# A change to a kernel

A Trainium2 kernel in Tile. Each change is traced through the code before it is run; then its result is given, and at the end why.

## The inputs

From the reference program:

~~~python
D_MODEL = 2048
BATCH = 1
SEQ = 128
DEPTH = 1
DEC_BATCH = 1
DEC_SEQ = 256
PAST_LEN = 128
GRID_W = 64
N_HEADS_A = 16
HEAD_DIM_A = 64
WIDTH_A = N_HEADS_A * HEAD_DIM_A
NA_ROWS = 8
NA_COLS = 16
N_GROUPS_B = 8
GROUP_DIM_B = 128
WIDTH_B = N_GROUPS_B * GROUP_DIM_B
CHUNK = 128
MIX_WIDTH = WIDTH_A + WIDTH_B
IN_WIDTH = 3 * WIDTH_A + 2 * WIDTH_B
D_FF = 5632
N_MOD = 9
EPS = 1e-6
Q_BLOCK = 128
NEG_INF = -1e30
kernel_name = "hybrid_natten_gmlp_macaron_prefix_dit"
_first_inputs = setup_inputs
_narrow_inputs = setup_inputs
~~~

The reference program's inputs, by name, type and shape:

~~~text
x_prompt: float32 [1, 128, 2048]
x_sample: float32 [1, 256, 2048]
cache_k: float32 [1, 1, 128, 16, 64]
cache_v: float32 [1, 1, 128, 16, 64]
c: float32 [1, 2048]
c_ctx: float32 [2048]
w_ada: float32 [1, 2048, 18432]
b_ada: float32 [1, 18432]
ffn1_norm: float32 [1, 2048]
ffn1_w_gate: float32 [1, 2048, 5632]
ffn1_w_up: float32 [1, 2048, 5632]
ffn1_w_down: float32 [1, 5632, 2048]
mix_norm: float32 [1, 2048]
w_in: float32 [1, 2048, 5120]
rpb: float32 [1, 16, 15, 31]
gmlp_norm: float32 [1, 1024]
w_s: float32 [1, 8, 128, 128]
b_s: float32 [1, 8, 128]
out_norm_a: float32 [1, 1024]
out_norm_b: float32 [1, 1024]
w_out: float32 [1, 2048, 2048]
ffn2_norm: float32 [1, 2048]
ffn2_w_gate: float32 [1, 2048, 5632]
ffn2_w_up: float32 [1, 2048, 5632]
ffn2_w_down: float32 [1, 5632, 2048]
final_norm: float32 [2048]
~~~

## The kernel

This version passes the check below. Parts that the changes do not touch are left out, as marked.

~~~python
from collections import deque
from contextlib import ExitStack
import concourse.bass as bass
import concourse.tile as tile
from concourse import mybir
from concourse.masks import make_identity
F32 = mybir.dt.float32
F32R = mybir.dt.float32r
BF16 = mybir.dt.bfloat16
AF = mybir.ActivationFunctionType
ALU = mybir.AluOpType
AX = mybir.AxisListType
P = 128
D = 2048
KT = D // P
T = 384
TC = 128
FF = 5632
NFF = FF // P
NMOD = 9
HD = 64
CW = 512
CK = 4
NRAW = 4
NADA = 2
EPS = 1e-6
GRID_W = 64
WIN = 16
NEG = -1e30
QUARTERS = (6, 6, 6, 4)
G0 = QUARTERS[0]
SEGS = ((0, TC), (TC, T))
TS = T + 2
BLOCKS = ((0, 2), (2, 4), (4, 6), (6, 8), (8, 12), (12, 16))
ADA_UNITS = tuple(((0, k0, k1), (1, k0, k1)) for k0, k1 in BLOCKS) + (tuple((2, k, k + 4) for k in range(0, KT, 4)),)
ADA_AFTER = (1,) * 44
NSEL = 8
C_BADA = 0
C_G1 = C_BADA + NMOD * KT
C_GM = C_G1 + KT
C_G2 = C_GM + KT
C_GF = C_G2 + KT
C_NA = C_GF + KT
C_NB = C_NA + 8
C_NG = C_NB + 8
C_MASK = C_NG + 8
C_SEL = C_MASK + GRID_W
NPAR = C_SEL + NSEL
MIX_ORDER = (("qk", 0), ("v", 0), ("qk", 1), ("v", 1), ("qk", 2), ("qk", 3),
             ("vg", 0), ("u", 0), ("vg", 1), ("u", 1))
def stage_halves(st):
    k0, k1 = BLOCKS[st]
    pairs = [(g, k) for g in range(G0) for k in range(k0, k1)]
    return [pairs[i:i + 2] for i in range(0, len(pairs), 2)]
def plan():
    kinds, pieces = [], []
    wh = 0
    def take_a():
        pieces.append((len(kinds), None))
        kinds.append("A")
    def take_w():
        nonlocal wh
        if wh % 2 == 0:
            kinds.append("W")
            take_w.chunk = len(kinds) - 1
        pieces.append((take_w.chunk, wh % 2))
        wh += 1
    for _ in range(2 * BLOCKS[0][1]):
        take_a()
    for n in ADA_AFTER:
# ... lines 71 to 84 left out
class Kernel:
    def __init__(self, ctx, tc, a):
        self.ctx, self.tc, self.nc, self.a = ctx, tc, tc.nc, a
    def setup(self):
        tc, nc, ctx, a = self.tc, self.nc, self.ctx, self.a
        self.main = ctx.enter_context(tc.tile_pool(name="main", bufs=1))
        self.rot = ctx.enter_context(tc.tile_pool(name="rot", bufs=2))
        self.wp = ctx.enter_context(tc.tile_pool(name="wp", bufs=3))
        self.acc = ctx.enter_context(tc.tile_pool(name="acc", bufs=5, space=bass.MemoryType.PSUM))
        self.mp = ctx.enter_context(tc.tile_pool(name="mp", bufs=3, space=bass.MemoryType.PSUM))
        self.dram = ctx.enter_context(tc.tile_pool(name="spill", bufs=1, space=bass.MemoryType.DRAM))
        self.par = self.tile1([P, NPAR], "par")
        nc.sync.dma_start(out=self.par, in_=a["par"])
        self.ones = self.tile1([P, P], "ones")
        nc.vector.memset(self.ones, 1.0 / 1024.0)
# ... lines 100 to 102 left out
        nc.vector.memset(self.eps, EPS)
        xall = self.tile1([P, KT, T], "x")
        self.xall = xall
        self.x = [xall[:, k, :] for k in range(KT)]
        self.hh = self.tile1([P, KT, TS], "hh", F32R)
        self.hl = self.tile1([P, KT, TS], "hl", F32R)
        self.m = [self.tile1([P, KT, 2], f"m{j}") for j in range(NMOD)]
        self.s = self.tile1([P, KT, 2], "s")
        self.kinds, self.pieces = plan()
        self.order = {k: [i for i, x in enumerate(self.kinds) if x == k] for k in "WA"}
        self.issued = {"W": 0, "A": 0}
        self.freed = {"W": 0, "A": 0}
        self.next_split = 0
        self.pos = 0
        self.slot = 0
        self.at = {}
        self.late = True
        self.wide = False
        self.defer = deque()
        self.room = 0
        self.limit = {"W": len(self.kinds), "A": 2 * BLOCKS[0][1]}
        self.raw = {}
        self.split = {}
        self.bg = deque()
    def later(self, slot, fn):
        self.at.setdefault(max(slot, self.slot), []).append(fn)
    def tile1(self, shape, name, dt=F32):
        return self.main.tile(shape, dt, tag=name, name=name)
    def tmp(self, tag, shape=(P, T), pool=None, bufs=None):
        pool = pool or self.rot
        return pool.tile(list(shape), F32, tag=tag, name=tag, bufs=bufs)
    def bank(self, u=0):
        if u == 3 and self.wide:
            return self.misc()
        return self.acc.tile([P, CW], F32, tag="acc", name="acc")
    def misc(self):
        return self.mp.tile([P, CW], F32, tag="mp", name="mp")
    def pump(self):
        nc = self.nc
        room = {"W": self.room, "A": NADA}
        while True:
            can = [self.order[k][n] for k, n in self.issued.items()
                   if n < min(len(self.order[k]), self.freed[k] + room[k], self.limit[k])]
            if not can:
                return
            c = min(can)
            k = self.kinds[c]
            if k == "A":
                raw = self.start.tile([P, CK * CW], F32, tag="rawa", name="rawa", bufs=NADA)
                src = self.a["wada_s"][self.issued[k]]
            else:
                raw = self.wp.tile([P, CK * CW], F32, tag="raw", name="raw", bufs=NRAW)
                src = self.a["ws"][self.issued[k]]
            (nc.gpsimd if k == "A" and self.issued[k] >= 6 else nc.sync).dma_start(out=raw, in_=src)
            self.raw[c] = raw
            self.issued[k] += 1
    def ahead(self):
        nc = self.nc
        while len(self.split) < 3 and self.next_split < len(self.pieces):
            c, half = self.pieces[self.next_split]
            if half is not None:
                if c not in self.raw:
                    break
                src = self.raw[c][:, half * 1024:(half + 1) * 1024]
                hi = self.wp.tile([P, 1024], F32R, tag="whi", name="whi")
                lo = self.wp.tile([P, 1024], F32R, tag="wlo", name="wlo")
                nc.scalar.copy(hi, src)
                nc.vector.tensor_sub(lo, src, hi.bitcast(F32))
                self.split[self.next_split] = (hi, lo)
                if half == 1:
                    self.done(c)
            self.next_split += 1
    def done(self, c):
        del self.raw[c]
        self.freed[self.kinds[c]] += 1
        self.pump()
    def half(self):
        if not self.late or self.pos not in self.split:
            self.ahead()
        c, half = self.pieces[self.pos]
        assert half is not None
        parts = self.split.pop(self.pos)
        self.pos += 1
        for fn in self.at.pop(self.slot, ()):
            fn()
        self.slot += 1
        if self.bg:
            self.bg.popleft()()
        return parts
    def three(self, bank, wh, wl, xh, xl, first, last, n):
        nc = self.nc
        o, xh, xl = bank[:, :n], xh[:, :n], xl[:, :n]
        nc.tensor.matmul(o, lhsT=wl, rhs=xh, start=first, stop=False)
        nc.tensor.matmul(o, lhsT=wh, rhs=xl, start=False, stop=False)
        nc.tensor.matmul(o, lhsT=wh, rhs=xh, start=False, stop=last)
    def prod_w(self, banks, xs, kts, first, last, after=None, n=T):
        hi, lo = self.half()
        for u in range(4):
            for kk, kt in enumerate(kts):
                w0 = kk * CW + u * P
                self.three(banks[u], hi[:, w0:w0 + P], lo[:, w0:w0 + P], *xs(kt),
                           first and kk == 0, last and kk == 1, n)
            if last and after is not None:
                after(u)
    def prod_x(self, banks, xs, kts, first, last, after=None):
        nc = self.nc
        hi, lo = self.half()
        for tt in range(3):
            for kk, kt in enumerate(kts):
                wh, wl = hi[:, kk * CW:(kk + 1) * CW], lo[:, kk * CW:(kk + 1) * CW]
                xh, xl = xs(kt)
# ... lines 214 to 220 left out
    def h_of(self, kt):
        return self.hh[:, kt, :], self.hl[:, kt, :]
    def ada_rows(self):
        nc = self.nc
        ct = self.tmp("ct", (P, KT, 2), bufs=1)
        nc.sync.dma_start(out=ct, in_=self.a["cT"])
        self.csil = self.start.tile([P, KT, 30 + NSEL], F32, tag="csil", name="csil", bufs=1)
        nc.vector.memset(self.csil, 0.0)
        nc.scalar.activation(self.csil[:, :, NSEL - 2:NSEL], ct, AF.Silu)
    def ada_chunk(self):
        nc = self.nc
        c, half = self.pieces[self.pos]
        assert half is None
        self.pos += 1
        unit = self.units[0]
        n = self.ada_n
        self.ada_n += 1
        nk = unit[0][2] - unit[0][1]
        cols = nk * P
        part, kc = n // nk, n % nk
        if n == 0:
            self.ada_bank = self.misc()
        raw = self.raw[c]
        nsub = CK * CW // cols
        w0 = NSEL - 2 - 2 * part
        done = n == nk * len(unit) - 1
        for q in range(nsub):
            r = 32 * (q % 4)
            nc.tensor.matmul(self.ada_bank[r:r + 32, :cols], lhsT=self.csil[:, nsub * kc + q, w0:w0 + 32],
                             rhs=raw[:, q * cols:(q + 1) * cols], start=n == 0 and q < 4,
                             stop=done and q >= nsub - 4, tile_position=(0, r))
        self.done(c)
        if not done:
            return
        sb = self.start.tile([P, CW], F32, tag="adasb", name="adasb", bufs=1)
        nc.vector.tensor_copy(sb[:, :cols], self.ada_bank[:, :cols])
        self.units.popleft()
        self.ada_n = 0
        self.defer.append(lambda: self.ada_unit(sb, unit, nk))
    def ada_unit(self, sb, unit, nk):
        nc = self.nc
        o = self.misc()
        w = 2 * len(unit)
        sel = self.par[:, C_SEL:C_SEL + w]
        for i in range(nk):
            nc.tensor.matmul(o[:, w * i:w * (i + 1)], lhsT=sb[:, i * P:(i + 1) * P], rhs=sel,
                             start=True, stop=True)
        ov = o[:, 0:w * nk].rearrange("p (a b) -> p a b", b=w)
        for part, (j, k0, k1) in enumerate(unit):
            b = self.par[:, C_BADA + j * KT + k0:C_BADA + j * KT + k1]
            nc.vector.tensor_tensor(out=self.m[j][:, k0:k1, :], in0=ov[:, :, 2 * part:2 * part + 2],
                                    in1=b.rearrange("p (a b) -> p a b", b=1).to_broadcast([P, nk, 2]), op=ALU.add)
        if j == 1:
            self.scales(0, C_G1, k0, k1)
            if k1 == KT:
                self.make_h(self.rs, *range(k0, k1))
            else:
                self.shift_cols(k0, k1)
                self.make_raw(*range(k0, k1))
    def settle(self):
        while self.defer:
            self.defer.popleft()()
    def scales(self, j, cg, k0=0, k1=KT):
        nc = self.nc
        g = self.par[:, cg + k0:cg + k1]
        nc.vector.scalar_tensor_tensor(
            out=self.s[:, k0:k1, :], in0=self.m[j + 1][:, k0:k1, :], scalar=1.0,
            in1=g.rearrange("p (a b) -> p a b", b=1).to_broadcast([P, k1 - k0, 2]),
            op0=ALU.add, op1=ALU.mult)
        self.shift = self.m[j]
    def csb_load(self, kh, slot):
        nc = self.nc
        def load():
            self.csb = self.ada.tile([P, 2, 1024], F32, tag="csb", name="csb", bufs=1)
            src = self.a["crow"]
            nc.gpsimd.dma_start(out=self.csb, in_=bass.AP(tensor=src.tensor, offset=src.offset + kh * 1024,
                                                        ap=[[0, P], [D, 2], [1, 1024]]))
        def act():
            nc.scalar.activation(self.csb, self.csb, AF.Silu)
        self.later(slot, load)
        self.later(slot + 2, act)
    def ada_queue(self, seq):
        self.aq = list(seq)
        self.aq_dma = self.aq_done = 0
        self.aw = {}
        self.seen = {}
    def ada_pump(self):
        while self.aq_dma < min(self.aq_done + 3, len(self.aq)):
            j, kt, kh = self.aq[self.aq_dma]
            t = self.ada.tile([P, 1024], F32, tag="adaw", name="adaw", bufs=3)
            self.nc.gpsimd.dma_start(out=t, in_=self.a["wada_t"][j - 2, kt, kh])
            self.aw[self.aq_dma] = t
            self.aq_dma += 1
    def ada_tile(self):
        nc = self.nc
        if self.aq_done >= len(self.aq):
            return
        self.ada_pump()
        j, kt, kh = self.aq[self.aq_done]
        t = self.aw.pop(self.aq_done)
        for v in range(2):
            acc = self.m[j][:, kt, v:v + 1]
            init = acc if (j, kt) in self.seen else self.par[:, C_BADA + j * KT + kt:C_BADA + j * KT + kt + 1]
            scr = self.ada.tile([P, 1024], BF16, tag="scr", name="scr", bufs=1)
            nc.vector.tensor_tensor_reduce(out=scr, in0=t, in1=self.csb[:, v, :], scale=1.0, scalar=init,
                                           op0=ALU.mult, op1=ALU.add, accum_out=acc)
        self.seen[(j, kt)] = True
        self.aq_done += 1
    def half_gate(self, j):
        self.nc.vector.tensor_scalar_mul(self.m[j], self.m[j], 0.5)
    def square(self, src):
        sq = self.tmp("sq", (P, TS))[:, :T]
        self.nc.scalar.square(sq, src)
        return sq
    def square_in(self, ssq, src, first):
        if first:
            self.nc.scalar.square(ssq, src)
        else:
            sq = self.square(src)
            self.nc.vector.tensor_add(ssq, ssq, sq)
    def grown(self, kt, ssq, raw):
        if raw:
            self.raw_hi(kt)
        sq = ssq if kt == 0 else self.square(self.x[kt])
        if kt == 0:
            self.nc.scalar.square(ssq, self.x[kt])
        def rest():
            if raw:
                self.raw_lo(kt)
            if kt:
                self.nc.vector.tensor_add(ssq, ssq, sq)
        self.settle()
        self.defer.append(rest)
    def rstd(self, ssq, width):
        nc = self.nc
        b = self.misc()
        nc.tensor.matmul(b[:, :T], lhsT=self.ones, rhs=ssq, start=True, stop=True)
        f = 1024.0 / width
        y, t, rs = self.tmp("sq", (P, TS))[:, :T], self.tmp("t"), self.tmp("rs")
        nc.scalar.activation(y, b[:, :T], AF.Abs_reciprocal_sqrt, bias=self.eps, scale=f)
        nc.vector.tensor_mul(t, y, y)
        nc.vector.scalar_tensor_tensor(out=t, in0=b[:, :T], scalar=EPS / f, in1=t, op0=ALU.add, op1=ALU.mult)
        nc.vector.tensor_scalar(out=t, in0=t, scalar1=-0.5 * f, scalar2=1.5, op0=ALU.mult, op1=ALU.add)
        nc.vector.tensor_mul(rs, t, y)
        return rs
    def shift_cols(self, k0=0, k1=KT):
        nc = self.nc
        nc.scalar.copy(self.hh[:, k0:k1, T:TS], self.shift[:, k0:k1, :])
        nc.vector.tensor_sub(self.hl[:, k0:k1, T:TS], self.shift[:, k0:k1, :],
                             self.hh.bitcast(F32)[:, k0:k1, T:TS])
    def raw_hi(self, kt):
        nc = self.nc
        for v, (a, b) in enumerate(SEGS):
            nc.scalar.activation(self.hh[:, kt, a:b], self.x[kt][:, a:b], AF.Copy, scale=self.s[:, kt, v:v + 1])
    def raw_lo(self, kt):
        nc = self.nc
        for v, (a, b) in enumerate(SEGS):
            nc.vector.scalar_tensor_tensor(out=self.hl[:, kt, a:b], in0=self.x[kt][:, a:b],
                                           scalar=self.s[:, kt, v:v + 1], in1=self.hh.bitcast(F32)[:, kt, a:b],
                                           op0=ALU.mult, op1=ALU.subtract)
    def make_raw(self, *kts):
        for kt in kts:
            self.raw_hi(kt)
        for kt in kts:
            self.raw_lo(kt)
    def make_h(self, rs, *kts):
        nc = self.nc
        hf = self.hh.bitcast(F32)
        for k in range(0, len(kts), 2):
            pair = [(kt, self.tmp("t")) for kt in kts[k:k + 2]]
            for kt, t in pair:
                for v, (a, b) in enumerate(SEGS):
                    nc.vector.scalar_tensor_tensor(out=t[:, a:b], in0=self.x[kt][:, a:b],
                                                   scalar=self.s[:, kt, v:v + 1], in1=rs[:, a:b],
                                                   op0=ALU.mult, op1=ALU.mult)
            for kt, t in pair:
                for v, (a, b) in enumerate(SEGS):
                    nc.scalar.activation(self.hh[:, kt, a:b], t[:, a:b], AF.Identity,
                                         bias=self.shift[:, kt, v:v + 1])
            for kt, t in pair:
                for v, (a, b) in enumerate(SEGS):
                    nc.vector.scalar_tensor_tensor(out=self.hl[:, kt, a:b], in0=t[:, a:b],
                                                   scalar=self.shift[:, kt, v:v + 1], in1=hf[:, kt, a:b],
                                                   op0=ALU.add, op1=ALU.subtract)
    def raw_out(self, src, rs):
        nc = self.nc
        t = self.tmp("t")
        nc.vector.tensor_mul(t, src[:, :T], rs)
        c = self.tmp("c", (P, 2))
        nc.vector.tensor_copy(c, src[:, T:TS])
        return t, c
    def glu(self, gi, u, src, rs=None, c=None):
        nc = self.nc
        f = 2 * gi + u // 2
        t = src
        if rs is not None:
            t, c = self.raw_out(src, rs)
        if u % 2 == 0:
            self.sil = self.ffn.tile([P, T], F32, tag="sil", name="sil", bufs=2)
            if c is None:
                nc.scalar.activation(self.sil, t, AF.Silu)
                return
            for v, (a, b) in enumerate(SEGS):
                nc.scalar.activation(self.sil[:, a:b], t[:, a:b], AF.Silu, bias=c[:, v:v + 1])
            return
        g = self.tmp("t")
        if c is None:
            nc.vector.tensor_mul(g, self.sil, t)
        else:
            for v, (a, b) in enumerate(SEGS):
                nc.vector.scalar_tensor_tensor(out=g[:, a:b], in0=t[:, a:b], scalar=c[:, v:v + 1],
                                               in1=self.sil[:, a:b], op0=ALU.add, op1=ALU.mult)
        gh, gl = self.gh[f][:, :T], self.gl[f][:, :T]
        nc.scalar.copy(gh, g)
        nc.vector.tensor_sub(gl, g, gh.bitcast(F32))
    def first_group(self, ssq, after):
        banks = [self.bank(u) for u in range(4)]
        rs = None
        for hf in range(8):
            self.prod_w(banks, self.h_of, (2 * hf, 2 * hf + 1), hf == 0, hf == 7,
                        lambda u: after(u, banks[u], rs), n=TS)
            if hf == 2:
                rs = self.rstd(ssq, float(D))
            if hf >= 4:
                self.make_h(rs, 2 * hf - 8, 2 * hf - 7)
        for i in range(4):
            self.later(self.slot + i, lambda kt=8 + 2 * i: self.make_h(rs, kt, kt + 1))
    def group_gu(self, gi):
        banks = [self.bank(u) for u in range(4)]
        for hf in range(8):
            self.prod_w(banks, self.h_of, (2 * hf, 2 * hf + 1), hf == 0, hf == 7,
                        lambda u: self.glu(gi, u, banks[u][:, :T]))
    def add_x(self, kt, src, gate):
        nc = self.nc
        for v, (a, b) in enumerate(SEGS):
            nc.vector.scalar_tensor_tensor(out=self.x[kt][:, a:b], in0=src[:, a:b], scalar=gate[:, kt, v:v + 1],
                                           in1=self.x[kt][:, a:b], op0=ALU.mult, op1=ALU.add)
    def down(self, ng, gate, ssq, raw=False):
        nch = ng // 2
        g_of = lambda f: (self.gh[f], self.gl[f])
        if raw:
            self.shift_cols()
        for dg in range(4):
            banks = [self.bank(u) for u in range(4)]
            def after(u):
                kt = 4 * dg + u
                self.add_x(kt, banks[u], gate)
                if ssq is not None:
                    self.grown(kt, ssq, raw)
            for hf in range(2 * nch):
                self.prod_w(banks, g_of, (2 * hf, 2 * hf + 1), hf == 0, hf == 2 * nch - 1, after)
            self.settle()
    def open_ffn(self, st):
        self.ffn = st.enter_context(self.tc.tile_pool(name="ffn", bufs=1))
    def g_tile(self, f):
        self.gh[f] = self.ffn.tile([P, TS], F32R, tag=f"gh{f}", name=f"gh{f}")
        self.gl[f] = self.ffn.tile([P, TS], F32R, tag=f"gl{f}", name=f"gl{f}")
    def g_tiles(self):
        self.gh, self.gl = {}, {}
        for f in range(2 * G0):
            self.g_tile(f)
    def first_quarter_staged(self):
        nc = self.nc
        parts = {}
        last = len(BLOCKS) - 1
        def after(st, g, u, bank):
            f = 2 * g + u // 2
            src = bank[:, :TS]
            if st == 0:
                tag = ("gh", "gl")[u % 2] + str(f)
                parts[f, u % 2] = self.ffn.tile([P, TS], F32, tag=tag, name="part_" + tag)
                if u % 2:
                    nc.vector.tensor_copy(parts[f, u % 2], src)
                else:
                    nc.scalar.copy(parts[f, u % 2], src)
                return
            part = parts[f, u % 2]
            if st < last:
                nc.vector.tensor_add(part, part, src)
                if st == last - 1:
                    nc.vector.tensor_mul(part[:, :T], part[:, :T], self.rs)
                return
            tot = self.tmp("sq", (P, TS))
            nc.vector.tensor_add(tot[:, :T], part[:, :T], src[:, :T])
            c = self.tmp("c", (P, 2))
            nc.vector.tensor_copy(c, part[:, T:TS])
            if u % 2 == 1:
                self.g_tile(f)
            self.glu(g, u, tot[:, :T], c=c)
        slot = 0
        banks = {}
        for st, (k0, k1) in enumerate(BLOCKS):
            for pairs in stage_halves(st):
                hi, lo = self.half()
                order = [(kk, u) for kk in range(2) for u in range(4)]
                if k1 - k0 > 1:
                    order.sort(key=lambda o: o[1])
                for kk, u in order:
                    g, kt = pairs[kk]
                    if kt == k0:
                        banks[g, u] = self.bank(u)
                    w0 = kk * CW + u * P
                    self.three(banks[g, u], hi[:, w0:w0 + P], lo[:, w0:w0 + P], *self.h_of(kt),
                               kt == k0, kt == k1 - 1, TS if st < last else T)
                    if kt == k1 - 1:
                        after(st, g, u, banks.pop((g, u)))
                self.ahead()
                self.settle()
                for _ in range(ADA_AFTER[slot] if slot < len(ADA_AFTER) else 0):
                    self.ada_chunk()
                slot += 1
    def open_mix(self, st):
        self.mix = st.enter_context(self.tc.tile_pool(name="mix", bufs=1))
    def mt(self, tag, shape, bufs=1):
        return self.mix.tile(list(shape), F32, tag=tag, name=tag, bufs=bufs)
    def group_qk(self, i, ssq=None):
        nc = self.nc
        qt = self.mt("qT", (P, 2, T), 2)
        kt_ = self.mt("kT", (P, 2, CW), 2)
        self.qT[i], self.kT[i] = qt, kt_
        nc.sync.dma_start(out=kt_[:, :, T:CW], in_=self.a["ckT"][:, 2 * i:2 * i + 2, :])
        def after(u, bank, rs=None):
            if rs is None:
                if u < 2:
                    nc.scalar.mul(qt[:, u, :], bank[:, :T], HD ** -0.5)
                else:
                    nc.vector.tensor_copy(kt_[:, u - 2, 0:T], bank[:, :T])
                return
            t, c = self.raw_out(bank, rs)
            if u < 2:
                nc.vector.tensor_scalar_mul(c, c, HD ** -0.5)
            for v, (a, b) in enumerate(SEGS):
                nc.scalar.activation(qt[:, u, a:b] if u < 2 else kt_[:, u - 2, a:b], t[:, a:b], AF.Identity,
                                     bias=c[:, v:v + 1], scale=HD ** -0.5 if u < 2 else 1.0)
        if ssq is not None:
            self.first_group(ssq, after)
        else:
            banks = [self.bank(u) for u in range(4)]
            for hf in range(8):
# ... lines 560 to 569 left out
        banks = [self.bank() for _ in range(3)]
        def after(tt):
            for e in range(2):
                nc.scalar.copy(vs[e][:, tt, :], banks[tt][:, 256 * e:256 * (e + 1)])
# ... lines 574 to 578 left out
    def att_bias(self, pair, e):
        nc = self.nc
        mask = self.par[:, C_MASK:C_MASK + GRID_W].rearrange("p (a b) -> p a b", a=1).to_broadcast([P, 8, GRID_W])
        b = self.mt("bias", (P, 2, 256), 3)
        nc.sync.dma_start(out=b, in_=self.a["bias"][2 * pair + e])
        bv = b.rearrange("p a (r k) -> p (a r) k", k=GRID_W)
        nc.gpsimd.tensor_tensor(out=bv, in0=bv, in1=mask, op=ALU.add)
        self.bias[(pair, e)] = b
# ... lines 587 to 594 left out
        bias = self.bias.pop((pair, e))
# ... lines 596 to 646 left out
    def att_ct(self):
        nc = self.nc
        pt = self.mt("pTc", (P, 2, TC), 2)
        b = self.misc()
        for e in range(2):
            nc.tensor.transpose(b[:, e * TC:(e + 1) * TC], self.SC[:, e, :], self.ident)
        nc.vector.tensor_copy(pt, b[:, 0:2 * TC].rearrange("p (a b) -> p a b", a=2))
        self.PTC = pt
# ... lines 655 to 671 left out
    def queue_att(self, i):
        for pr in range(2):
            self.bg += [lambda pr=pr: self.att_s(i, pr, 0), lambda pr=pr: self.att_s(i, pr, 1),
                        lambda pr=pr: self.att_c(i, pr), lambda: self.att_t(0), lambda: self.att_t(1),
                        self.att_ct, lambda pr=pr: self.att_v(i, pr)]
    def group_vg(self, j):
        nc = self.nc
        vg = self.mt("vg", (P, 3, CW), 1)
        banks = [self.bank() for _ in range(3)]
        st = self.mt("st", (P, 2, 12), 2)
        def after(tt):
            nc.scalar.activation(vg[:, tt, :], banks[tt], AF.Gelu_apprx_tanh)
            for g in range(4):
                sq = self.tmp("sq", (P, TS))
                seg = vg[:, tt, g * P:(g + 1) * P]
                nc.vector.tensor_tensor_reduce(out=sq[:, 0:P], in0=seg, in1=seg, scale=1.0, scalar=0.0,
                                               op0=ALU.mult, op1=ALU.add,
                                               accum_out=st[:, 0, 4 * tt + g:4 * tt + g + 1])
        for hf in range(8):
            self.prod_x(banks, self.h_of, (2 * hf, 2 * hf + 1), hf == 0, hf == 7, after)
        def norm():
            v, y, t = (self.mt(n, (P, 12), 2) for n in ("n0", "n1", "n2"))
            nc.scalar.activation(y, st[:, 0, :], AF.Abs_reciprocal_sqrt, bias=self.eps, scale=1.0 / P)
            nc.vector.tensor_scalar(out=v, in0=st[:, 0, :], scalar1=1.0 / P, scalar2=EPS, op0=ALU.mult, op1=ALU.add)
            nc.vector.tensor_mul(t, y, y)
            nc.vector.scalar_tensor_tensor(out=t, in0=v, scalar=-0.5, in1=t, op0=ALU.mult, op1=ALU.mult)
            nc.vector.scalar_tensor_tensor(out=st[:, 1, :], in0=t, scalar=1.5, in1=y, op0=ALU.add, op1=ALU.mult)
            for tt in range(3):
                for g in range(4):
                    seg = vg[:, tt, g * P:(g + 1) * P]
                    nc.vector.tensor_scalar_mul(seg, seg, st[:, 1, 4 * tt + g:4 * tt + g + 1])
        def gate(g):
            gg = 4 * j + g
            b = self.misc()
            for tt in range(3):
                nc.tensor.matmul(b[:, tt * P:(tt + 1) * P], lhsT=vg[:, tt, g * P:(g + 1) * P],
                                 rhs=self.wsT[:, gg, :], start=True, stop=True)
            bs = self.bs[:, gg, :].rearrange("p (a b) -> p a b", a=1).to_broadcast([P, 3, P])
            nc.vector.scalar_tensor_tensor(out=self.x[8 + gg].rearrange("p (a b) -> p a b", a=3),
                                           in0=b[:, :T].rearrange("p (a b) -> p a b", a=3),
                                           scalar=self.par[:, C_NG + gg:C_NG + gg + 1], in1=bs,
                                           op0=ALU.mult, op1=ALU.add)
        self.later(self.slot + 1, norm)
        for g in range(4):
            self.later(self.slot + 3 + g, lambda g=g: gate(g))
    def group_u(self, j, late):
        nc = self.nc
        banks = [self.bank(u) for u in range(4)]
        if j == 0:
            self.ssb = self.tmp("ssq")
        def after(u):
            gg = 4 * j + u
            t = self.tmp("t")
            nc.scalar.activation(t, banks[u][:, :T], AF.Gelu_apprx_tanh)
            nc.vector.tensor_mul(self.x[8 + gg], self.x[8 + gg], t)
            self.square_in(self.ssb, self.x[8 + gg], gg == 0)
        for hf in range(8):
            self.prod_w(banks, self.h_of, (2 * hf, 2 * hf + 1), hf == 0, hf == 7, after)
            late(hf)
    def out_h(self, rs, *kts):
        nc = self.nc
        ts = [(kt, self.tmp("t"), self.par[:, C_NA + kt:C_NA + kt + 1]) for kt in kts]
        for kt, t, g in ts:
            nc.vector.tensor_mul(t, self.x[kt], rs)
        for kt, t, g in ts:
            nc.scalar.activation(self.hh[:, kt, :T], t, AF.Copy, scale=g)
        for kt, t, g in ts:
            nc.vector.scalar_tensor_tensor(out=self.hl[:, kt, :T], in0=t, scalar=g,
                                           in1=self.hh.bitcast(F32)[:, kt, :T],
                                           op0=ALU.mult, op1=ALU.subtract)
    def mixer(self, ssq):
        nc, a = self.nc, self.a
        self.qT, self.kT, self.V, self.S, self.PT, self.bias = {}, {}, {}, {}, {}, {}
        self.wsT = self.mt("wsT", (P, 8, P))
        nc.sync.dma_start(out=self.wsT, in_=a["wsT"])
        self.bs = self.mt("bs", (P, 8, P))
        src = a["bs"]
        nc.sync.dma_start(out=self.bs, in_=bass.AP(tensor=src.tensor, offset=src.offset, ap=[[0, P], [P, 8], [1, P]]))
        keep = self.dram.tile([P, KT, T], F32, tag="keep", name="keep")
        self.later(self.slot + 12, lambda: nc.sync.dma_start(out=keep, in_=self.xall))
        self.att_bias(0, 0)
        self.att_bias(0, 1)
        self.ssa = self.tmp("ssq")
        have = set()
        for kind, j in MIX_ORDER:
            if kind == "qk":
                self.group_qk(j, ssq if j == 0 else None)
                have.add(("qk", j))
            elif kind == "v":
                self.group_v(j)
                have |= {("v", 2 * j), ("v", 2 * j + 1)}
            elif kind == "vg":
                self.group_vg(j)
            else:
                def late(hf):
                    if j == 0:
                        return
                    if hf == 2:
                        assert not self.bg
                        self.rsa = self.rstd(self.ssa, 1024.0)
                    if hf in (3, 4, 5, 6):
                        self.out_h(self.rsa, 2 * hf - 6, 2 * hf - 5)
                self.group_u(j, late)
            for i in range(4):
                if ("qk", i) in have and ("v", i) in have and ("att", i) not in have:
                    have.add(("att", i))
                    self.queue_att(i)
        self.keep = keep
    def mixer_tail(self, hf):
        if hf == 0:
            self.rsb = self.rstd(self.ssb, 1024.0)
        elif hf < 3:
            for kt in (4 + 4 * hf, 6 + 4 * hf):
                self.out_h(self.rsb, kt, kt + 1)
            if hf == 2:
                for k in range(0, KT, 4):
                    self.nc.sync.dma_start(out=self.xall[:, k:k + 4, :], in_=self.keep[:, k:k + 4, :])
    def w_out(self, gate, ssq):
        self.shift_cols()
        for dg in range(4):
            banks = [self.bank(u) for u in range(4)]
            def after(u):
                kt = 4 * dg + u
                self.add_x(kt, banks[u], gate)
                self.grown(kt, ssq, False)
            for hf in range(8):
                self.prod_w(banks, self.h_of, (2 * hf, 2 * hf + 1), hf == 0, hf == 7, after)
                if dg == 0:
                    self.mixer_tail(hf)
                if dg == 3 and hf != 6:
                    self.make_raw(*(range(2 * hf, 2 * hf + 2) if hf < 6 else range(12, 16)))
            self.settle()
    def spread(self, runs, first, end):
        gap = 4
        gaps = [0 if kh is None else gap for _, kh in runs]
        slots = [sl for sl in range(first, end) if sl not in self.ends]
        width = (len(slots) - sum(gaps)) / sum(n for n, _ in runs)
        pos = 0.0
        for (n, kh), g in zip(runs, gaps):
            if kh is not None:
                self.csb_load(kh, slots[int(pos) + 1])
            pos += g
            for i in range(n):
                self.later(slots[int(pos + i * width)], self.ada_tile)
            pos += n * width
    def run(self):
        nc, a = self.nc, self.a
        self.setup()
        first = sum(len(stage_halves(st)) for st in range(len(BLOCKS)))
        groups = [QUARTERS[0]] * 4
        for n in QUARTERS[1:]:
            groups += [8] * n + [n] * 4
        groups += [8] * (len(MIX_ORDER) + 4)
        for n in QUARTERS:
            groups += [8] * n + [n] * 4
        self.ends = set()
        for n in groups:
            first += n
            self.ends.add(first - 1)
        self.ada_n = 0
        self.units = deque(ADA_UNITS)
        with ExitStack() as st:
            self.open_ffn(st)
            st0 = ExitStack()
            self.start = st0.enter_context(self.tc.tile_pool(name="start", bufs=1))
            self.ada_rows()
            self.pump()
            xin = lambda k, n=4: nc.sync.dma_start(out=self.xall[:, k:k + n, :], in_=a["xT"][:, k:k + n, :])
            xin(0, 2)
            self.gh, self.gl = {}, {}
            for _ in range(2 * BLOCKS[0][1]):
                self.ada_chunk()
            self.settle()
            self.room = 2
            self.limit["A"] = len(self.kinds)
            self.pump()
            xin(2, 2)
            self.later(8, lambda: setattr(self, "room", NRAW))
            ssq = self.tmp("ssq")
            def squares(k):
                for kt in range(k, k + 4):
                    self.square_in(ssq, self.x[kt], kt == 0)
            def norm():
                self.rs = self.rstd(ssq, float(D))
            for k, sl in ((4, 6), (8, 12), (12, 18)):
                self.later(sl, lambda k=k: xin(k))
            for k, sl in ((0, 9), (4, 12), (8, 16), (12, 22)):
                self.later(sl, lambda k=k: squares(k))
            self.later(24, norm)
            self.first_quarter_staged()
            self.late = False
            self.wide = True
            st0.close()
            self.ada = st.enter_context(self.tc.tile_pool(name="ada", bufs=1))
            one = [(j, k) for j in (3, 4) for k in range(KT)]
            two = [(j, k) for j in (5, 6, 7) for k in range(KT)]
            self.ada_queue([(j, k, 0) for j, k in one] + [(j, k, 1) for j, k in one + two]
                           + [(j, k, 0) for j, k in two])
            self.half_gate(2)
            for kt in range(0, BLOCKS[-1][0], 2):
                self.later(self.slot + kt, lambda kt=kt: self.make_h(self.rs, kt, kt + 1))
            end = self.slot + 2 * (4 * sum(QUARTERS[1:]) + 2 * sum(QUARTERS[:3]))
            self.spread(((32, 0), (80, 1), (48, 0)), self.slot + 12, end)
            self.down(QUARTERS[0], self.m[2], None)
            for qi, n in enumerate(QUARTERS[1:]):
                for g in range(n):
                    self.group_gu(g)
                lastq = qi == len(QUARTERS) - 2
                if lastq:
                    self.scales(3, C_GM)
                    ssq = self.tmp("ssq")
                self.down(n, self.m[2], ssq if lastq else None, raw=lastq)
            assert self.aq_done == len(self.aq) and not self.at
        with ExitStack() as st:
            self.open_mix(st)
            self.wide = False
            self.mixer(ssq)
            self.wide = True
        ssq = self.tmp("ssq")
        self.scales(6, C_G2)
        with ExitStack() as st:
            self.ada = st.enter_context(self.tc.tile_pool(name="ada", bufs=1))
            self.ada_queue([(8, k, 0) for k in range(KT)] + [(8, k, 1) for k in range(KT)])
            self.spread(((11, 0),), self.slot + 5, self.slot + 24)
            self.spread(((5, None), (16, 1)), self.slot + 44, self.slot + 77)
            self.later(self.slot + 77, lambda: self.half_gate(8))
            self.w_out(self.m[5], ssq)
            self.open_ffn(st)
            self.g_tiles()
            for qi, n in enumerate(QUARTERS):
                for g in range(n):
                    if qi == 0 and g == 0:
                        self.first_group(ssq, lambda u, bank, rs: self.glu(0, u, bank, rs))
                    else:
                        self.group_gu(g)
                lastq = qi == len(QUARTERS) - 1
                if lastq:
                    ssq = self.tmp("ssq")
                    nc.scalar.activation(self.tmp("c", (P, 2))[:, 0:1], self.eps, AF.Abs_reciprocal_sqrt)
                self.down(n, self.m[8], ssq if lastq else None)
            rs = self.rstd(ssq, float(D))
            for k, n in ((0, 1), (1, 1)) + tuple((k, 2) for k in range(2, KT, 2)):
                for kt in range(k, k + n):
                    nc.vector.scalar_tensor_tensor(out=self.x[kt], in0=self.x[kt],
                                                   scalar=self.par[:, C_GF + kt:C_GF + kt + 1],
                                                   in1=rs, op0=ALU.mult, op1=ALU.mult)
                nc.sync.dma_start(out=a["out_y"][:, k:k + n, :], in_=self.xall[:, k:k + n, :])
def chunks(w, cols):
    import numpy as np
    parts = np.concatenate([w[:, c] for c in cols], axis=1)
    r, n = parts.shape
    k = CK * CW // n
    return parts.reshape(r // (k * P), k, P, n).transpose(0, 2, 1, 3).reshape(r // (k * P), P, CK * CW)
def layout(i):
# ... lines 926 to 928 left out
    def cols(v, n):
        return v.reshape(n, P).T
    qi = np.arange(P) % GRID_W
    ki = np.arange(GRID_W)
    start = np.clip(qi - WIN // 2, 0, GRID_W - WIN)
    inside = (ki[None, :] >= start[:, None]) & (ki[None, :] < start[:, None] + WIN)
    mask = np.where(inside, 0.0, NEG).astype(f32)
    sel = (np.arange(P)[:, None] % 32 == np.arange(NSEL)[None, :]).astype(f32)
    par = np.concatenate([
        cols(f["b_ada"][0], NMOD * KT), cols(f["ffn1_norm"][0], KT), cols(f["mix_norm"][0], KT),
# ... lines 939 to 941 left out
    xT = x.T.reshape(KT, P, T).transpose(1, 0, 2)
# ... lines 943 to 946 left out
    for j, k0, k1 in (part for unit in ADA_UNITS for part in unit):
# ... lines 948 to 950 left out
    def gu(n, gi):
        cs = []
        for ff in (2 * gi, 2 * gi + 1):
            for w in ("w_gate", "w_up"):
                cs.append(f[f"{n}_{w}"][0][:, ff * P:(ff + 1) * P])
        return chunks(np.concatenate(cs, axis=1), [slice(0, CW)])
    def ffn(n, staged):
        res = []
        g0 = 0
        wd = f[f"{n}_w_down"][0]
        for qi_, ng in enumerate(QUARTERS):
# ... lines 962 to 984 left out
    for dg in range(4):
# ... lines 986 to 991 left out
    bias = np.empty((16, P, 2, 4, GRID_W), f32)
# ... lines 993 to 996 left out
    bias = bias.reshape(16, P, 2, 256)
# ... lines 998 to 1003 left out
_OUTS = {"out_y": (P, KT, T), "out_k": (P, 8, TC), "out_v": (TC, 1024)}
def kernel(**inputs):
# ... lines 1006 to 1011 left out
    for name, v in arrays.items():
        args[name] = nc.dram_tensor(name, v.shape, mybir.dt.from_np(v.dtype), kind="ExternalInput").ap()
    for name, shape in _OUTS.items():
        args[name] = nc.dram_tensor(name, shape, F32, kind="ExternalOutput").ap()
# ... lines 1016 to 1027 left out
~~~

## The check

Each version is built for the chip and then run in the instruction-level simulator with its race detector on. The run must end, and the outputs must be finite and agree with the reference within bounds. A version can fail by a data race, a semaphore race, a deadlock, NaN or inf, wrong values, a read of memory that it has not written, or a refusal by the build. The simulator fills memory that was never written with NaN and refuses most reads of bytes that still belong to an earlier tile. Tile gives a tile its slot at its first write; tiles of one tag take their slots in the order in which the code first writes them, while other ready work may be reordered; a deadlock over slots is found when the kernel is built.

## Change 1, to the kernel above

~~~diff
--- before.py
+++ after.py
@@ -32,9 +32,10 @@
 SEGS = ((0, TC), (TC, T))
 TS = T + 2
 BLOCKS = ((0, 2), (2, 4), (4, 6), (6, 8), (8, 12), (12, 16))
-ADA_UNITS = tuple(((0, k0, k1), (1, k0, k1)) for k0, k1 in BLOCKS) + (tuple((2, k, k + 4) for k in range(0, KT, 4)),)
-ADA_AFTER = (1,) * 44
-NSEL = 8
+ADA_UNITS = tuple(((0, k0, k1), (1, k0, k1)) for k0, k1 in BLOCKS)
+ADA_AFTER = (1,) * 28
+NSEL = 4
+LATE = 36
 C_BADA = 0
 C_G1 = C_BADA + NMOD * KT
 C_GM = C_G1 + KT
@@ -124,6 +125,7 @@
         self.raw = {}
         self.split = {}
         self.bg = deque()
+        self.lag = None
     def later(self, slot, fn):
         self.at.setdefault(max(slot, self.slot), []).append(fn)
     def tile1(self, shape, name, dt=F32):
@@ -179,6 +181,7 @@
     def half(self):
         if not self.late or self.pos not in self.split:
             self.ahead()
+        self.lagged()
         c, half = self.pieces[self.pos]
         assert half is not None
         parts = self.split.pop(self.pos)
@@ -273,7 +276,8 @@
         if j == 1:
             self.scales(0, C_G1, k0, k1)
             if k1 == KT:
-                self.make_h(self.rs, *range(k0, k1))
+                for i in range(k1 - k0):
+                    self.later(self.slot + 2 * i, lambda kt=k0 + i: self.make_h(self.rs, kt))
             else:
                 self.shift_cols(k0, k1)
                 self.make_raw(*range(k0, k1))
@@ -299,11 +303,12 @@
             nc.scalar.activation(self.csb, self.csb, AF.Silu)
         self.later(slot, load)
         self.later(slot + 2, act)
-    def ada_queue(self, seq):
+    def ada_queue(self, seq, more=False):
         self.aq = list(seq)
         self.aq_dma = self.aq_done = 0
         self.aw = {}
-        self.seen = {}
+        if not more:
+            self.seen = {}
     def ada_pump(self):
         while self.aq_dma < min(self.aq_done + 3, len(self.aq)):
             j, kt, kh = self.aq[self.aq_dma]
@@ -416,6 +421,7 @@
         if rs is not None:
             t, c = self.raw_out(src, rs)
         if u % 2 == 0:
+            self.lagged()
             self.sil = self.ffn.tile([P, T], F32, tag="sil", name="sil", bufs=2)
             if c is None:
                 nc.scalar.activation(self.sil, t, AF.Silu)
@@ -432,7 +438,11 @@
                                                in1=self.sil[:, a:b], op0=ALU.add, op1=ALU.mult)
         gh, gl = self.gh[f][:, :T], self.gl[f][:, :T]
         nc.scalar.copy(gh, g)
-        nc.vector.tensor_sub(gl, g, gh.bitcast(F32))
+        self.lag = lambda: nc.vector.tensor_sub(gl, g, gh.bitcast(F32))
+    def lagged(self):
+        if self.lag is not None:
+            self.lag()
+            self.lag = None
     def first_group(self, ssq, after):
         banks = [self.bank(u) for u in range(4)]
         rs = None
@@ -455,7 +465,31 @@
         for v, (a, b) in enumerate(SEGS):
             nc.vector.scalar_tensor_tensor(out=self.x[kt][:, a:b], in0=src[:, a:b], scalar=gate[:, kt, v:v + 1],
                                            in1=self.x[kt][:, a:b], op0=ALU.mult, op1=ALU.add)
-    def down(self, ng, gate, ssq, raw=False):
+    def put_y(self, kt, src, first):
+        if first:
+            self.nc.scalar.copy(self.x[kt], src[:, :T])
+        else:
+            self.nc.vector.tensor_add(self.x[kt], self.x[kt], src[:, :T])
+    def join(self, ng, src, gate):
+        free = range(2 * ng, 2 * G0)
+        tiles = {}
+        def load(kt):
+            f = free[kt // 2 % len(free)]
+            t = self.ffn.tile([P, TS], F32, tag=("gh", "gl")[kt % 2] + str(f), name="xo")
+            self.nc.sync.dma_start(out=t[:, :T], in_=src[:, kt, :])
+            tiles[kt] = t
+        def add(kt):
+            t = tiles.pop(kt)
+            for v, (a, b) in enumerate(SEGS):
+                self.nc.scalar.mul(self.x[kt][:, a:b], self.x[kt][:, a:b], gate[:, kt, v:v + 1])
+            self.nc.vector.tensor_add(self.x[kt], self.x[kt], t[:, :T])
+            if kt + 2 * len(free) < KT:
+                load(kt + 2 * len(free))
+        for kt in range(2 * len(free)):
+            self.later(self.slot, lambda kt=kt: load(kt))
+        for kt in range(KT):
+            self.later(self.slot + 8 + 3 * kt // 2, lambda kt=kt: add(kt))
+    def down(self, ng, gate, ssq, raw=False, first=False):
         nch = ng // 2
         g_of = lambda f: (self.gh[f], self.gl[f])
         if raw:
@@ -464,8 +498,10 @@
             banks = [self.bank(u) for u in range(4)]
             def after(u):
                 kt = 4 * dg + u
-                self.add_x(kt, banks[u], gate)
-                if ssq is not None:
+                if ssq is None:
+                    self.put_y(kt, banks[u], first)
+                else:
+                    self.add_x(kt, banks[u], gate)
                     self.grown(kt, ssq, raw)
             for hf in range(2 * nch):
                 self.prod_w(banks, g_of, (2 * hf, 2 * hf + 1), hf == 0, hf == 2 * nch - 1, after)
@@ -499,14 +535,14 @@
                 nc.vector.tensor_add(part, part, src)
                 if st == last - 1:
                     nc.vector.tensor_mul(part[:, :T], part[:, :T], self.rs)
+                    for v, (a, b) in enumerate(SEGS):
+                        nc.scalar.activation(part[:, a:b], part[:, a:b], AF.Identity, bias=part[:, T + v:T + v + 1])
                 return
-            tot = self.tmp("sq", (P, TS))
-            nc.vector.tensor_add(tot[:, :T], part[:, :T], src[:, :T])
-            c = self.tmp("c", (P, 2))
-            nc.vector.tensor_copy(c, part[:, T:TS])
+            tot = self.tmp("sq", (P, TS))[:, :T]
+            nc.vector.tensor_add(tot, part[:, :T], src[:, :T])
             if u % 2 == 1:
                 self.g_tile(f)
-            self.glu(g, u, tot[:, :T], c=c)
+            self.glu(g, u, tot)
         slot = 0
         banks = {}
         for st, (k0, k1) in enumerate(BLOCKS):
@@ -524,7 +560,8 @@
                                kt == k0, kt == k1 - 1, TS if st < last else T)
                     if kt == k1 - 1:
                         after(st, g, u, banks.pop((g, u)))
-                self.ahead()
+                if slot < LATE:
+                    self.ahead()
                 self.settle()
                 for _ in range(ADA_AFTER[slot] if slot < len(ADA_AFTER) else 0):
                     self.ada_chunk()
@@ -787,8 +824,10 @@
                 for k in range(0, KT, 4):
                     self.nc.sync.dma_start(out=self.xall[:, k:k + 4, :], in_=self.keep[:, k:k + 4, :])
     def w_out(self, gate, ssq):
-        self.shift_cols()
         for dg in range(4):
+            if dg == 3:
+                self.scales(6, C_G2)
+                self.shift_cols()
             banks = [self.bank(u) for u in range(4)]
             def after(u):
                 kt = 4 * dg + u
@@ -801,6 +840,7 @@
                 if dg == 3 and hf != 6:
                     self.make_raw(*(range(2 * hf, 2 * hf + 2) if hf < 6 else range(12, 16)))
             self.settle()
+            self.nc.sync.dma_start(out=self.keep[:, 4 * dg:4 * dg + 4, :], in_=self.xall[:, 4 * dg:4 * dg + 4, :])
     def spread(self, runs, first, end):
         gap = 4
         gaps = [0 if kh is None else gap for _, kh in runs]
@@ -858,25 +898,30 @@
             for k, sl in ((0, 9), (4, 12), (8, 16), (12, 22)):
                 self.later(sl, lambda k=k: squares(k))
             self.later(24, norm)
+            one = [(j, k) for j in (2, 3, 4) for k in range(KT)]
+            two = [(j, k) for j in (5, 6, 7) for k in range(KT)]
+            nrest = 11
+            self.ada_queue([(j, k, 0) for j, k in one] + [(j, k, 1) for j, k in one + two]
+                           + [(j, k, 0) for j, k in two[:-nrest]])
+            def switch():
+                assert not self.units
+                st0.close()
+                self.ada = st.enter_context(self.tc.tile_pool(name="ada", bufs=1))
+                self.wide = True
+            self.later(31, switch)
+            self.spread(((3, 0),), 46, 58); self.spread(((45, None), (96, 1), (48 - nrest - 4 - 24, 0)), 58, 222); self.spread(((24, None),), 222, 249); self.spread(((4, None),), 249, 264)
+            self.later(LATE, lambda: setattr(self, "late", False))
             self.first_quarter_staged()
-            self.late = False
-            self.wide = True
-            st0.close()
-            self.ada = st.enter_context(self.tc.tile_pool(name="ada", bufs=1))
-            one = [(j, k) for j in (3, 4) for k in range(KT)]
-            two = [(j, k) for j in (5, 6, 7) for k in range(KT)]
-            self.ada_queue([(j, k, 0) for j, k in one] + [(j, k, 1) for j, k in one + two]
-                           + [(j, k, 0) for j, k in two])
-            self.half_gate(2)
             for kt in range(0, BLOCKS[-1][0], 2):
                 self.later(self.slot + kt, lambda kt=kt: self.make_h(self.rs, kt, kt + 1))
-            end = self.slot + 2 * (4 * sum(QUARTERS[1:]) + 2 * sum(QUARTERS[:3]))
-            self.spread(((32, 0), (80, 1), (48, 0)), self.slot + 12, end)
-            self.down(QUARTERS[0], self.m[2], None)
+            self.down(QUARTERS[0], self.m[2], None, first=True)
             for qi, n in enumerate(QUARTERS[1:]):
+                lastq = qi == len(QUARTERS) - 2
+                if lastq:
+                    self.half_gate(2)
+                    self.join(n, a["xT"], self.m[2])
                 for g in range(n):
                     self.group_gu(g)
-                lastq = qi == len(QUARTERS) - 2
                 if lastq:
                     self.scales(3, C_GM)
                     ssq = self.tmp("ssq")
@@ -888,17 +933,19 @@
             self.mixer(ssq)
             self.wide = True
         ssq = self.tmp("ssq")
-        self.scales(6, C_G2)
         with ExitStack() as st:
             self.ada = st.enter_context(self.tc.tile_pool(name="ada", bufs=1))
+            self.ada_queue([(j, k, 0) for j, k in two[-nrest:]], True)
+            self.spread(((nrest, 0),), self.slot + 1, self.slot + 24)
+            self.w_out(self.m[5], ssq)
             self.ada_queue([(8, k, 0) for k in range(KT)] + [(8, k, 1) for k in range(KT)])
-            self.spread(((11, 0),), self.slot + 5, self.slot + 24)
-            self.spread(((5, None), (16, 1)), self.slot + 44, self.slot + 77)
-            self.later(self.slot + 77, lambda: self.half_gate(8))
-            self.w_out(self.m[5], ssq)
+            self.spread(((16, 0), (16, 1)), self.slot + 12, self.slot + 150)
             self.open_ffn(st)
             self.g_tiles()
             for qi, n in enumerate(QUARTERS):
+                if qi == len(QUARTERS) - 1:
+                    self.half_gate(8)
+                    self.join(n, self.keep, self.m[8])
                 for g in range(n):
                     if qi == 0 and g == 0:
                         self.first_group(ssq, lambda u, bank, rs: self.glu(0, u, bank, rs))
@@ -908,7 +955,7 @@
                 if lastq:
                     ssq = self.tmp("ssq")
                     nc.scalar.activation(self.tmp("c", (P, 2))[:, 0:1], self.eps, AF.Abs_reciprocal_sqrt)
-                self.down(n, self.m[8], ssq if lastq else None)
+                self.down(n, self.m[8], ssq if lastq else None, first=qi == 0)
             rs = self.rstd(ssq, float(D))
             for k, n in ((0, 1), (1, 1)) + tuple((k, 2) for k in range(2, KT, 2)):
                 for kt in range(k, k + n):
~~~

### Trace

1. The hunks in diff order.
- Constants: six ada units, `ADA_AFTER` of 28, `NSEL` 4, new `LATE = 36`.
- `self.lag` added in `setup`; `half` calls `lagged()` after `ahead()`.
- `ada_unit`: for the last block, `make_h` moves to slots `self.slot + 2*i`.
- `ada_queue(more)`: keeps `seen`.
- `glu`: the `gl` subtraction becomes `self.lag`, keeping a "t" tile alive longer.
- `put_y`, `join`, `down(first)`: x becomes an unscaled accumulator, and the old x returns by DMA into tags gh8..gl11.
- `first_quarter_staged`: the bias is added to `part` on ScalarE, and `ahead` stops at `LATE`.
- `w_out`: `scales(6)` and `shift_cols` move to dg 3; `keep` is rewritten after each dg.
- `run`: `switch` at slot 31, new queues and spreads, m[2] through `ada_tile`.
Partly left out: att_c, att_s, att_t, att_v, ffn, group_qk, group_v, kernel, layout, plan, prod_x, setup; nothing is guessed about the missing lines.

2. Ada chunk count. Units take 4,4,4,4,8,8 chunks, 32 in all; 4 run first and 28 follow, one after each of slots 0..27. Unit 5 ends after slot 27. `csil` is 34 wide: part 0 has w0=2 and part 1 has w0=0, so w0+32 is at most 34. Silu sits at columns 2:4, giving rows 0,1 and 2,3; `sel` has w=4. Consistent.

3. Does the last block's h arrive before stage 5? Stages have 6,6,6,6,12,12 halves, so stage 5 begins at slot 36. The deferred unit runs in the settle of slot 28, when `self.slot` is 29. `make_h` for kt 12..15 therefore runs at slots 29,31,33,35. `self.rs` comes at slot 24, and `s[12:16]` is written at settle 28. All precede slot 36.

4. `switch` at slot 31. Could a start tile be touched afterwards? The last `rawa` and `adasb` readers are emitted at slots 27 and 28, `units` is empty, and all 32 A chunks are issued. `ada` opens at 31 and the first `csb_load` is at slot 47. With `wide`, u=3 goes to `mp`, which has three bufs and no ada bank left. The pool sizes are nearly unchanged: start is about 20 KiB, ada 22 KiB as before. Closed.

5. `LATE`. At slot 36 the piece was split at the end of slot 33; the setattr then makes each later `half` call `ahead` itself. At most three splits are held with three bufs, and each new one replaces a piece whose matmuls are already emitted.

6. Stage 4 bias: `part[:, T+v]` is the shift product over blocks 0..4, the same value the old code copied into `c`. Stage 5 runs with n=T on complete h. The in-place ScalarE Identity with a [P,1] SBUF bias is legal: the Trainium skill's ScalarE page on activation LUTs has the bias as an immediate or per-partition pointer. `glu` with c None takes the plain Silu and multiply. Values match.

7. x overwritten too early? `down(first=True)` starts at slot 48 with 6 halves per dg. `make_h` for pairs 0,2,4,6,8,10 runs at slots 48,50,...,58. `put_y` for kt 0..3 comes at slot 53, kt 4..7 at 59, kt 8..11 at 65. Pair 6,7 is at 54 and pair 10,11 at 58, so each read precedes its overwrite. In the second FFN `first_group` and its four later slots finish reading x well before the first down.

8. Ada sequence of part one: 48+96+37 = 181 tiles. The spreads hold 3+45+96+9+24+4 = 181. First range 46..57 without 53: 11 slots, width 7/3; load at 47, Silu at 49, tiles at 50, 52, 55. Middle range: 164 slots minus 23 ends is 141, width 133/150, last index 140. Third: 23 slots, last index 22. The last stays below 264, which is 48+24+72+72+48. So the assert on `aq_done` and `self.at` holds. Tiles (2,k,1) are numbers 48..63, done long before `half_gate(2)` at slot 216; j 3 and 4 are done before `scales(3)` at 248. `wada_t[j - 2]` gives index 0 for j=2, in range; its content is filled in left-out lines.

9. `join` in part one: n=4, free f = 8..11, eight loads for kt 0..7. The old gh8..gl11 were last read in the previous down, so the single slot is released. `add(kt)` reads t, then `load(kt+8)` takes the same tag: kt 0 and kt 8 both give gh8. Adds run at offsets 8..30 (3*15//2 = 22), and the quarter has 32 slots before its down. x becomes gate*y + x0, then `add_x` adds the last quarter gated. `nc.scalar.mul` with a [P,1] multiplier is the per-partition scale the same ScalarE page allows; that this wrapper takes an AP is not printed, a small residue.

10. The lag. Is `gl` written before a matmul reads it? `half` runs `lagged()` before returning parts, so before the down's first matmul. Could the held "t" deadlock? Worst place: `first_group` at hf 7, where u=3 leaves g pending and `make_h(rs, 6, 7)` takes two "t" tiles out of two bufs. The first takes the slot of the raw_out tile. The second needs g's slot, released by the subtraction, which is written later, in the next `half`. That subtraction needs only g and gh, not a new "t", and its gl tag is free; it is not a first write of tag "t". As other ready work it may be scheduled ahead, so no cycle follows from the stated allocation rule. At u=2 `raw_out` precedes `lagged()`, but the slot of u=1's t is free.

11. `w_out` and `keep`. The reload from `keep` is at dg 0 hf 2; the first write-back comes after that dg's `add_x` at hf 7. These are accesses to a Tile DRAM tile, tracked as the reload is. The Trainium skill's DMA page requires waiting on completion between such DMAs; Tile generates those waits from the tile's access history. `join` then reads post-mixer x.

12. The rest queue: (7,5..15) with kh 0, `seen` retained, so accumulation continues. Range slot+1..slot+23 without 3 ends: 20 slots, width 16/11, last index 18. All precede dg 3 at slot+24, where `scales(6)` reads m[7]. `make_raw` follows `scales` and `shift_cols`. The m[8] tiles end before slot+150; `half_gate(8)` is at slot+216.

13. Weighing. No fault followed to an end. The riskiest access is the delayed read of g across `make_h` in `first_group`, closed by `self.lag = lambda: nc.vector.tensor_sub(gl, g, gh.bitcast(F32))` being ready without any "t" slot. A builder deadlock there ranks first among what could go wrong. The forecast is a pass.

Verdict before the run: it passes the check (chance of passing: 77 in 100).

### Result

The version deadlocked.

~~~text
DeadlockException: Deadlock detected!
Tile adaw_15911 (needed by I-15912, InstDMACopy from kernel.py::316) is waiting for a slot of tag 'adaw' (without tag= or offset=, a tile's tag is its name) of pool 'ada' (bufs=3); all of that tag's slots are held by adaw_15815, adaw_15817, adaw_15819.
Tile raw_15520 (needed by I-15521, InstDMACopy from kernel.py::158) is waiting for a slot of tag 'raw' (without tag= or offset=, a tile's tag is its name) of pool 'wp' (bufs=4); all of that tag's slots are held by raw_15172, raw_15240, raw_15312, raw_15398.
Tile t_15456 (needed by I-15459, InstTensorScalarPtr from kernel.py::398) is waiting for a slot of tag 't' (without tag= or offset=, a tile's tag is its name) of pool 'rot' (bufs=2); all of that tag's slots are held by t_15451, t_15455.
If the tiles on a line above must be live at the same time, raise bufs= for their tag or give some of them another tag.
  line 1063, in kernel: with tile.TileContext(nc) as tc:
~~~

## Trying a fix

Step 10 reached this place and wrongly closed it. In `first_group` at hf 7, `glu` for u=3 takes `g` and only stores its subtraction in `self.lag`. Then `make_h(rs, 6, 7)` writes two "t" tiles before releasing either. Recounting the numbers, t_15451 fits `g`, t_15455 the first tile of the pair, and t_15456 the second, whose first write is I-15459. Only the stored subtraction frees `g`, and it is traced in the next `half`, behind that waiting write; the builder did not move it ahead. The adaw and raw lines are likely followers of the stalled work. The new `self.lag` set this off. The subtraction can be traced before the pair. A call in `first_group` supplies that and keeps the delay elsewhere: `half` already flushes before its `at` functions, and `glu` for u=2 takes one tile only.

~~~diff
--- before.py
+++ after.py
@@ -453,4 +453,5 @@
                 rs = self.rstd(ssq, float(D))
             if hf >= 4:
+                self.lagged()
                 self.make_h(rs, 2 * hf - 8, 2 * hf - 7)
         for i in range(4):
~~~

At hf 7 the subtraction now precedes both "t" writes, so `g` and the raw_out tile each give back a slot without later work. At hf 4 to 6, and in the `group_qk` use, nothing is pending and the call does nothing. No tile or byte is added and values stay equal. The remaining risk is a second fault behind the build stop, in the second `join`, the rewritten `keep` or left-out layout lines. A pass is likely. Chance of passing: 85 in 100.

The patched version passed the check.

The pass confirms that tracing the deferred subtraction before the pair removes the deadlock, with no second fault behind it for this check; the patched version was not run on a chip. The patch cures the fault for the check. It gives up the delay only for the u = 3 subtraction of the second FFN's `first_group`. A `self.lagged()` at the head of `make_h` would be another place. No `bufs=` was changed, and the adaw and raw waits went away with the same call, which bears out reading them as followers.

## Why change 1 failed

The deciding rule comes from the code and the message: a tag with `bufs=2` cannot serve three live tiles when the read that releases one of them is held behind the third tile's first write in the order of their engine. Here the builder did not move the subtraction forward. Before change 1 `nc.vector.tensor_sub(gl, g, gh.bitcast(F32))` followed the copy at once, which protected these lines.

On a chip. The build stops while the instructions are being ordered, so no program exists and nothing reaches a chip.

The trace in hindsight. Step 10 failed. It found the exact place, the three tiles and the two slots, then closed with "As other ready work it may be scheduled ahead, so no cycle follows from the stated allocation rule." That took for granted that the subtraction would be taken ahead of the waiting write. That the subtraction itself needs no "t" slot is true, but it does not show that the subtraction is taken before an earlier instruction that waits for a slot.

The printed code was enough to see the risk: `self.lag` is run only by `half` or by the even-u branch of `glu`, and in `first_group` at hf 7 neither lies between g's write and `make_h`. The other `make_h` uses inside the second FFN are the direct calls at hf 4 to 6, before any g of that FFN is written, and closures in `self.at`, which run after `self.lagged()`. No deferred read of g comes behind those, so one call in `first_group` was enough.

Step 13 inherits the error: it names this as the riskiest access and closes it with the same readiness argument. The tile and slot counts in steps 2, 3, 8, 9 and 12 hold.

To carry over. When a change defers the last read of a tile in a rotating tag, count the tiles of that tag, that one included, that are live together at any point before the deferred read in code order. If they are more than `bufs`, do not rely on the scheduler to move the read forward.
